# Respacing the late modulation-row chunks in the middle head passes: vector-engine positions and the sync engine's load order

A Trainium2 kernel in raw Bass, reviewed for correctness before it was run.

## The reference

~~~python
import jax, jax.numpy as jnp
from jax import lax
import numpy as np
D_MODEL = 1024
BATCH = 1
SEQ = 1024
DEPTH = 1
GRID_W = 64
CTX_LEN = 256
HGRN_HEADS = 4
HGRN_KEY = 128
HGRN_VAL = 128
HGRN_KDIM = HGRN_HEADS * HGRN_KEY
HGRN_WIDTH = HGRN_HEADS * HGRN_VAL
CONV_WIDTH = D_MODEL - HGRN_WIDTH
CONV_KERNEL = 31
CONV_PAD = CONV_KERNEL // 2
CHUNK = 64
D_FF = (((8 * D_MODEL + 2) // 3 + 255) // 256) * 256
N_MOD = 6
EPS = 1e-6
F_MIN = 1e-30
PROJ_SIZES = (HGRN_KDIM, HGRN_KDIM, HGRN_KDIM, HGRN_WIDTH, HGRN_WIDTH, CONV_WIDTH, CONV_WIDTH)
D_IN = sum(PROJ_SIZES)
kernel_name = "hybrid_hgrn2_conformer_dit_block"
def rms_norm(x, g):
    xf = x.astype(jnp.float32)
    y = xf * lax.rsqrt(jnp.mean(xf * xf, axis=-1, keepdims=True) + EPS)
    return (y * g.astype(jnp.float32)).astype(x.dtype)
def layer_norm(x, g, b):
    xf = x.astype(jnp.float32)
    mu = jnp.mean(xf, axis=-1, keepdims=True)
    var = jnp.mean(jnp.square(xf - mu), axis=-1, keepdims=True)
    y = (xf - mu) * lax.rsqrt(var + EPS)
    return (y * g.astype(jnp.float32) + b.astype(jnp.float32)).astype(x.dtype)
def modulate(x, gain, shift, scale):
    return rms_norm(x, gain) * (1 + scale) + shift
def split_proj(p):
    return jnp.split(p, list(np.cumsum(PROJ_SIZES)[:-1]), axis=-1)
def lower_bound(P, l):
    p = jax.nn.softmax(P.astype(jnp.float32), axis=0)
    return (jnp.cumsum(p, axis=0) - p[0])[l]
def forget_gate(pre, lb):
    s = jax.nn.sigmoid(pre.astype(jnp.float32))
    f = lb + (1 - lb) * s
    one_minus_f = (1 - lb) * (1 - s)
    return one_minus_f, jnp.log(jnp.maximum(f, F_MIN))
def hgrn_inputs(p, lb_f, lb_b):
    B, L = p[0].shape[:2]
    heads = lambda t, d: t.astype(jnp.float32).reshape(B, L, HGRN_HEADS, d)
    q = heads(p[0], HGRN_KEY) * (HGRN_KEY ** -0.5)
    k_f, lf_f = forget_gate(p[1], lb_f)
    k_b, lf_b = forget_gate(p[2], lb_b)
    v = heads(p[3], HGRN_VAL)
    return (q, heads(k_f, HGRN_KEY), heads(k_b, HGRN_KEY), v,
            heads(lf_f, HGRN_KEY), heads(lf_b, HGRN_KEY))
def gla_scan(q, k, v, logf, s0):
    B, L, H, _ = q.shape
    V = v.shape[-1]
    n = L // CHUNK
    to_chunks = lambda t: t.reshape(B, n, CHUNK, H, t.shape[-1]).transpose(1, 0, 3, 2, 4)
    mask = jnp.tril(jnp.ones((CHUNK, CHUNK), bool))[:, :, None]
    def step(S, inp):
        qc, kc, vc, gc = inp
        b = jnp.cumsum(gc, axis=2)
        o_inter = jnp.einsum('bhtk,bhkv->bhtv', qc * jnp.exp(b), S)
        diff = b[:, :, :, None, :] - b[:, :, None, :, :]
        decay = jnp.where(mask, jnp.exp(jnp.where(mask, diff, 0.0)), 0.0)
        A = jnp.einsum('bhtk,bhtsk,bhsk->bhts', qc, decay, kc)
        o = o_inter + jnp.einsum('bhts,bhsv->bhtv', A, vc)
        b_last = b[:, :, -1:, :]
        S_new = (jnp.exp(b_last[:, :, 0, :])[..., None] * S
                 + jnp.einsum('bhsk,bhsv->bhkv', kc * jnp.exp(b_last - b), vc))
        return S_new, o
    S, o = lax.scan(step, s0, (to_chunks(q), to_chunks(k), to_chunks(v), to_chunks(logf)))
    o = o.transpose(1, 0, 3, 2, 4).reshape(B, L, H, V)
    return o, S
def hgrn_bidir(q, k_f, k_b, v, lf_f, lf_b, s0_f, s0_b):
    flip = lambda t: jnp.flip(t, axis=1)
    o_f, s_f = gla_scan(q, k_f, v, lf_f, s0_f)
    o_b, s_b = gla_scan(flip(q), flip(k_b), flip(v), flip(lf_b), s0_b)
    return o_f + flip(o_b), s_f, s_b
def hgrn_readout(o, p_g, onorm_g):
    B, L = o.shape[:2]
    y = o * lax.rsqrt(jnp.mean(o * o, axis=-1, keepdims=True) + EPS) * onorm_g.astype(jnp.float32)
    y = y.reshape(B, L, HGRN_WIDTH) * jax.nn.silu(p_g.astype(jnp.float32))
    return y.astype(p_g.dtype)
def conv_branch(p_a, p_b, dw_w, dw_b, ln_g, ln_b, rows):
    u = p_a * jax.nn.sigmoid(p_b)
    B, L, C = u.shape
    seqs = u.reshape(B * rows, L // rows, C)
    y = lax.conv_general_dilated(seqs, dw_w.reshape(CONV_KERNEL, 1, C).astype(u.dtype),
                                 window_strides=(1,), padding=[(CONV_PAD, CONV_PAD)],
                                 dimension_numbers=('NWC', 'WIO', 'NWC'),
                                 feature_group_count=C)
    y = y.reshape(B, L, C) + dw_b
    return jax.nn.silu(layer_norm(y, ln_g, ln_b))
def mixer_output(o, p, rows, w_out, onorm_g, dw_w, dw_b, ln_g, ln_b):
    a = hgrn_readout(o, p[4], onorm_g)
    b = conv_branch(p[5], p[6], dw_w, dw_b, ln_g, ln_b, rows)
    return jnp.concatenate([a, b], axis=-1) @ w_out
def swiglu(h, wg, wu, wd):
    return (jax.nn.silu(h @ wg) * (h @ wu)) @ wd
def setup_inputs(seed: int = 0) -> dict:
    key = jax.random.key(seed)
    ks = jax.random.split(key, 24)
    f32 = jnp.float32
    nrm = lambda k, shape, s: jax.random.normal(k, shape, f32) * s
    gain = lambda k, shape: 1.0 + 0.05 * jax.random.normal(k, shape, f32)
    return {
        "x": nrm(ks[0], (BATCH, SEQ, D_MODEL), 1.0),
        "c": nrm(ks[1], (BATCH, D_MODEL), 1.0),
        "ctx": nrm(ks[2], (BATCH, CTX_LEN, D_MODEL), 1.0),
        "c_ctx": nrm(ks[3], (D_MODEL,), 1.0),
        "w_mod": nrm(ks[4], (DEPTH, D_MODEL, N_MOD * D_MODEL), 0.5 * D_MODEL ** -0.5),
        "b_mod": nrm(ks[5], (DEPTH, N_MOD * D_MODEL), 0.02),
        "pre_mix_g": gain(ks[6], (DEPTH, D_MODEL)),
        "post_mix_g": gain(ks[7], (DEPTH, D_MODEL)),
        "pre_ffn_g": gain(ks[8], (DEPTH, D_MODEL)),
        "post_ffn_g": gain(ks[9], (DEPTH, D_MODEL)),
        "w_in": nrm(ks[10], (DEPTH, D_MODEL, D_IN), D_MODEL ** -0.5),
        "w_out": nrm(ks[11], (DEPTH, D_MODEL, D_MODEL), D_MODEL ** -0.5),
        "hgrn_lb_fwd": nrm(ks[12], (DEPTH, HGRN_KDIM), 1.0),
        "hgrn_lb_bwd": nrm(ks[13], (DEPTH, HGRN_KDIM), 1.0),
        "hgrn_onorm_g": gain(ks[14], (DEPTH, HGRN_VAL)),
        "conv_dw_w": nrm(ks[15], (DEPTH, CONV_KERNEL, CONV_WIDTH), CONV_KERNEL ** -0.5),
        "conv_dw_b": nrm(ks[16], (DEPTH, CONV_WIDTH), 0.02),
        "conv_ln_g": gain(ks[17], (DEPTH, CONV_WIDTH)),
        "conv_ln_b": nrm(ks[18], (DEPTH, CONV_WIDTH), 0.02),
        "ffn_w_gate": nrm(ks[19], (DEPTH, D_MODEL, D_FF), D_MODEL ** -0.5),
        "ffn_w_up": nrm(ks[20], (DEPTH, D_MODEL, D_FF), D_MODEL ** -0.5),
        "ffn_w_down": nrm(ks[21], (DEPTH, D_FF, D_MODEL), D_FF ** -0.5),
    }
def reference(x, c, ctx, c_ctx, w_mod, b_mod, pre_mix_g, post_mix_g, pre_ffn_g, post_ffn_g,
              w_in, w_out, hgrn_lb_fwd, hgrn_lb_bwd, hgrn_onorm_g, conv_dw_w, conv_dw_b,
              conv_ln_g, conv_ln_b, ffn_w_gate, ffn_w_up, ffn_w_down):
    B, L, _ = x.shape
    rows = L // GRID_W
    zero_state = jnp.zeros((B, HGRN_HEADS, HGRN_KEY, HGRN_VAL), jnp.float32)
    sc = jax.nn.silu(c)
    scc = jax.nn.silu(c_ctx)[None]
    xc = ctx
    for l in range(DEPTH):
        last = l == DEPTH - 1
        mx = jnp.split((sc @ w_mod[l] + b_mod[l])[:, None, :], N_MOD, axis=-1)
        mc = jnp.split((scc @ w_mod[l] + b_mod[l])[:, None, :], N_MOD, axis=-1)
        lb_f = lower_bound(hgrn_lb_fwd, l)
        lb_b = lower_bound(hgrn_lb_bwd, l)
        px = split_proj(modulate(x, pre_mix_g[l], mx[0], mx[1]) @ w_in[l])
        pc = split_proj(modulate(xc, pre_mix_g[l], mc[0], mc[1]) @ w_in[l])
        oc, s_f, s_b = hgrn_bidir(*hgrn_inputs(pc, lb_f, lb_b), zero_state, zero_state)
        ox, _, _ = hgrn_bidir(*hgrn_inputs(px, lb_f, lb_b), s_f, s_b)
        mix_x = mixer_output(ox, px, rows, w_out[l], hgrn_onorm_g[l], conv_dw_w[l],
                             conv_dw_b[l], conv_ln_g[l], conv_ln_b[l])
        x = x + mx[2] * rms_norm(mix_x, post_mix_g[l])
        hx = swiglu(modulate(x, pre_ffn_g[l], mx[3], mx[4]), ffn_w_gate[l], ffn_w_up[l], ffn_w_down[l])
        x = x + mx[5] * rms_norm(hx, post_ffn_g[l])
        if not last:
            mix_c = mixer_output(oc, pc, 1, w_out[l], hgrn_onorm_g[l], conv_dw_w[l],
                                 conv_dw_b[l], conv_ln_g[l], conv_ln_b[l])
            xc = xc + mc[2] * rms_norm(mix_c, post_mix_g[l])
            hc = swiglu(modulate(xc, pre_ffn_g[l], mc[3], mc[4]), ffn_w_gate[l], ffn_w_up[l], ffn_w_down[l])
            xc = xc + mc[5] * rms_norm(hc, post_ffn_g[l])
    return x
_drawn_inputs = setup_inputs
def setup_inputs(seed=0):
    import zlib
    import numpy as np
    out = dict(_drawn_inputs(seed))
    spreads = {}
    factors = {'ctx': 8.0,
     'c_ctx': 8.0,
     'post_mix_g': 3.716,
     'pre_ffn_g': 2.999,
     'post_ffn_g': 3.787,
     'hgrn_onorm_g': 5.134,
     'conv_dw_b': 7.192,
     'conv_ln_g': 4.607,
     'conv_ln_b': 21.7}
    for name, (base, spread) in spreads.items():
        noise = np.random.default_rng([zlib.crc32(name.encode()), seed]).standard_normal(out[name].shape)
        drawn = base * np.exp(spread * noise) if base else spread * noise
        out[name] = __import__('jax').numpy.asarray(drawn.astype(out[name].dtype))
    for name, factor in factors.items():
        out[name] = (out[name] * factor).astype(out[name].dtype)
    return out
~~~

## The kernel before

This version passed the check below.

Parts that the change does not touch are left out, as marked.

~~~python
from contextlib import ExitStack
import numpy as np
import concourse.bass as bass
from concourse import mybir
F32 = mybir.dt.float32
F32R = mybir.dt.float32r
U8 = mybir.dt.uint8
ALU = mybir.AluOpType
ACT = mybir.ActivationFunctionType
P = 128
DM = 1024
KT = DM // P
SEQ = 1024
CTX = 256
TOK = CTX + SEQ
XT, CT = SEQ // P, CTX // P
NT = XT + CT
HEADS = 4
GRID = 64
ROWS = SEQ // GRID
TAPS = 31
PAD = TAPS // 2
DFF = 2816
FT = DFF // P
EPS = 1e-6
F_MIN = 1e-30
BANK = 512
LEVELS = 7
TORD = list(range(CT, NT)) + list(range(CT))
GROUPS = [range(0, 4), range(4, 8), range(8, 10)]
XBANK = [0, 1, 2, 4, 6, 3, 5, 7] + [3 + r % 5 for r in range(16)]
R_C, R_CC, R_BM, R_PREM, R_PREF, R_POSTM, R_POSTF, R_LBF, R_LBB, R_DWB, R_LNG, R_LNB, R_ON = (
    0, 8, 16, 64, 72, 80, 88, 96, 100, 104, 108, 112, 116)
NVEC = 117
TILES = [("b", 3072), ("a", 2560), ("ff", 512), ("fb", 1024), ("q", 0), ("g", 2048), ("v", 1536)]
NTILE = len(TILES)
UNITS = [(p, kind, n) for p, (kind, _) in enumerate(TILES)
         for n in range(3 if kind in ("ff", "fb", "v") else 2)]
UNITS.insert(-1, (NTILE - 1, "vt", 0))
UNITS += [(NTILE - 1, "vt", 1), (NTILE - 1, "vt", 2)]
NUNIT = len(UNITS)
GRING = 3
GEMM_BY = ["dve" if k in ("g", "a") else "act" for _, k, _ in UNITS]
SCAN = 3
USES = [("level", l, hf) for l in range(LEVELS + 1) for hf in range(2)]
_scan = [[("turn", g, d) for d in range(2)] for g in range(SCAN)], [[("outer", g, d) for d in range(2)] for g in range(SCAN)]
USES += _scan[0][0]
for _g in range(SCAN):
    USES += _scan[1][_g]
    if _g + 1 < SCAN:
        USES += _scan[0][_g + 1]
USES += [("o", 0, 0), ("o", 1, 0), ("ssq", 0, 0), ("rb", 0, 0), ("rb", 1, 0)]
NUSE = len(USES)
LRING, LBASE = 5, 3
USE_BY = ["act" if u[0] in ("turn", "ssq") or u[:2] == ("level", 0) else "dve" for u in USES]
def ordinal(by, i):
    return by[:i].count(by[i])
def ring_wait(by, ring, i):
    n = len(by)
    j = i - ring if i >= ring else max(k for k in range(n) if k % ring == i % ring)
    return by[j], ordinal(by, j), 0 if i >= ring else 1
LEVEL_AT = [0, 1, 2, 3, 4, 5, 6, 7]
TURN_AT, OUTER_AT = 8, 9
OUT_AT = 12
PE_STEPS = [[] for _ in UNITS]
for _i, _u in enumerate(USES):
    _at = {"level": LEVEL_AT[_u[1] % 8], "turn": TURN_AT + _u[1], "outer": OUTER_AT + _u[1], "o": OUT_AT,
           "ssq": OUT_AT + 1, "rb": OUT_AT + 2}[_u[0]]
    PE_STEPS[_at].append(_i)
CHUNKS_FIRST = [3, 3, 2, 2, 2, 2, 2]
CHUNK_LATE = [(0, 1), (1, 0), (1, 1), (2, 1)]
NLATE = len(CHUNK_LATE)
TAPS_FIRST = [0, 0, 0, 0, 2, 2, 2, 2, 2, 2, 3, 3, 3, 3, 2, 2, 2, 0, 0, 0]
TAPS_AFTER = [0, 0, 0, 0, 1, 1, 1, 1, 3, 2, 4, 1, 6, 3, 3, 3, 0, 1, 0, 0]
assert sum(TAPS_FIRST) == sum(TAPS_AFTER) == TAPS - 1
assert sum(CHUNKS_FIRST) == 2 * KT and 2 * NLATE == KT
WO_ORDER = [0, 1, 2, 4, 5, 6, 7, 3]
CAT_ORDER = [(k, hf) for hf in range(2) for k in range(4, 8)]
EARLY = [0, 1, 2]
PARTS = [(t, n) for t in (4, 5, 0, 1, 2, 3, 6, 7) for n in range(2)]
PART_STEPS = {2: 3, 3: 2, 4: 1, 5: 1, 6: 2, 7: 4, 8: 3}
TAIL, TAIL_AT = [("sum", 0), ("sum", 1)], [0, 0]
NORM_AT = {4: ("var", 0), 5: ("rb", 0), 9: ("var", 1), 10: ("rb", 1)}
for _u in range(2, OUT_AT + 2):
    _n = sum(v for k, v in PART_STEPS.items() if k < _u)
    _at = [NORM_AT[_u]] if _u in NORM_AT else []
    _at += [("part",) + p for p in PARTS[_n:_n + PART_STEPS.get(_u, 0)]]
    _at += {OUT_AT: [("gate", 0), ("gate", 1)]}.get(_u, [])
    _at += {9: [("rest", 0, 0), ("rest", 0, 1)], 10: [("rest", 1, 0), ("rest", 1, 1)],
            11: [("rest", 2, 0)], OUT_AT + 1: [("rest", 2, 1)]}.get(_u, [])
    TAIL += _at
    TAIL_AT += [_u] * len(_at)
TAIL_BY = ["held" if u == ("sum", 1) else "dve" if u[0] in ("sum", "rb", "rest") else "act" for u in TAIL]
TAIL_BANK = [0, 2]
for _u in TAIL_AT[2:]:
    TAIL_BANK.append(1 - (len(TAIL_BANK) % 2) if _u < 8 else (len(TAIL_BANK) + 2) % 3)
LAST_EARLY = TAIL.index(("part",) + PARTS[-1])
def taps_after(after, u):
    return range(sum(after[:u]), sum(after[:u + 1]))
N_GACT, N_GDVE = GEMM_BY.count("act"), GEMM_BY.count("dve")
N_UACT, N_UDVE = USE_BY.count("act"), USE_BY.count("dve")
NK = LEVELS + 1
NSTATE = 2 * 3 * SCAN
BODY_STEPS = 41
NGROUP = FT // 2
def scan_chunk(d, n):
    if d == 0:
        return n
    return CT - 1 - n if n < CT else NT - 1 - (n - CT)
def last_unit(p):
    return max(u for u, (q, kind, _) in enumerate(UNITS) if q == p and kind != "vt")
def kernel_program(nc, x, ctx, w_mod, w_in, w_out, ffn_w_gate, ffn_w_up, ffn_w_down,
                   conv_dw_w, vectors, ident_in, masks_in, out):
    with ExitStack() as es:
        free = [(nc.sbuf_base + 31) // 32 * 32]
        spot = {}
        def sb(name, shape, dt=F32, offset=None):
            if offset is None:
                offset = free[0]
                free[0] += (int(np.prod(shape[1:])) * (1 if dt == U8 else 4) + 31) // 32 * 32
            spot[name] = offset
            return nc.alloc_sbuf_tensor_at(name, shape, dt, offset=offset)
        RAW = 3
        def align(to):
            free[0] = (free[0] + to - 1) // to * to
        def slots(name, places, dt=F32R):
            return [sb(f"{name}{'abcdef'[i]}", [P, 2, DM], dt, offset=o) for i, o in enumerate(places)]
        align(512)
        RAW0 = free[0]
        RING = [RAW0, RAW0 + 8192, RAW0 + 16384]
        ring = slots("ring", RING)
        ring_in = slots("ringin", RING, F32)
        free[0] = RAW0 + 28672
        ident = sb("ident", [P, P])
        masks = sb("masks", [P, LEVELS, P], U8)
        vec = sb("vec", [P, NVEC])
        taps = sb("taps", [P, 4, TAPS])
        mod = sb("mod", [P, 6, KT, 2])
        gain = sb("gain", [P, KT, 2])
        gain2 = sb("gain2", [P, KT])
        gate = sb("gate", [P, 2, KT])
        silc = sb("silc", [P, KT, 32])
        sel = sb("sel", [P, 2, 2])
        silt = sb("silt", [P, 2, KT])
        lb = sb("lb", [P, 3, 8])
        lbt = sb("lbt", [P, 3, 8])
        ones = sb("ones", [P, P])
        eps = sb("eps", [P, 1])
        ss = sb("ss", [P, 2, NT])
        rr = sb("rr", [P, 2, NT])
        hss = sb("hss", [P, 2, XT])
        lss = sb("lss", [P, 2, XT])
        align(512)
        hT = sb("hT", [P, 2, KT, TOK], F32R)
        A0 = spot["hT"]
        cat = sb("cat", [P, 8, SEQ])
        W0 = free[0]
        F = sb("F", [P, 2, TOK])
        K = sb("K", [P, 2, TOK])
        Q = sb("Q", [P, 2, SEQ])
        qraw = sb("qraw", [P, SEQ])
        T = sb("T", [P, 2, TOK // 2])
        V = sb("V", [P, NT, P])
        AT = sb("AT", [P, SEQ])
        S = sb("S", [P, 2, XT, P])
        KC = sb("KC", [P, SEQ], offset=spot["S"])
        KTok = sb("KTok", [P, 2, 3, P])
        free[0] += 1024
        conv_u = sb("conv_u", [P, SEQ])
        assert free[0] <= nc.sbuf_usable_end, (free[0], nc.sbuf_usable_end)
        xst = sb("xst", [P, NT, DM], offset=W0)
        xfull = sb("xfull", [P, 4, BANK], offset=W0 + 40960)
        vrow = sb("vrow", [P, P], offset=W0 + 49152)
        trow = sb("trow", [P, 4 * P], offset=W0 + 49152 + 512)
        junk = sb("junk", [P, DM], offset=W0 + 49152 + 2560)
        mask32 = sb("mask32", [P, LEVELS, P], offset=W0 + 49152 + 2560 + 4096)
        mraw = sb("mraw", [P, KT, DM], offset=spot["cat"])
        mrow = sb("mrow", [P, 2, BANK], offset=A0 + 32768)
        macc = sb("macc", [P, 2, DM], offset=spot["K"])
        vT = sb("vT", [P, 2, BANK], offset=RAW0 + RAW * 2 * DM * 4)
        diag = sb("diag", [P, 8, P], offset=RAW0 + RAW * 2 * DM * 4)
        arena = sb("arena", [P, 28 * DM], offset=A0)
        cat_hi_t = sb("cathi", [P, 8, DM], F32R, offset=A0)
        cat_lo_t = sb("catlo", [P, 8, DM], F32R, offset=spot["cat"])
        sig_t = sb("sigt", [P, 8, DM], offset=A0)
        WO_AT = {0: A0 + 32768, 1: A0 + 40960, 2: A0 + 49152, 3: A0 + 49152, 4: A0 + 57344, 5: A0 + 65536,
                 6: A0 + 73728, 7: RAW0 + 20480}
        wo_t = [sb(f"wo{k}", [P, 2, DM], F32R, offset=WO_AT[k]) for k in range(KT)]
        wo_in = [sb(f"woin{k}", [P, 2, DM], offset=WO_AT[k]) for k in range(KT)]
        PART_AT = [spot["conv_u"]] + [RAW0 + 4096 * i for i in range(5)] + [W0, W0 + 4096]
        part = [sb(f"part{t}", [P, DM], offset=PART_AT[t]) for t in range(XT)]
        mixt = sb("mixt", [P, DM], offset=W0 + 43008)
        x2t = sb("x2t", [P, KT, P], offset=W0 + 47104)
        Gb = sb("Gb", [P, DM], offset=W0 + 51200)
        junkm = sb("junkm", [P, DM], offset=W0 + 55296)
        row_acc = sb("rowacc", [P, DM], offset=W0 + 47104)
        row_raw = [sb(f"rowraw{i}", [P, DM], offset=o) for i, o in enumerate((W0 + 55296, spot["conv_u"]))]
        h2f = sb("h2f", [P, KT, P], offset=spot["conv_u"])
        h2Ta = sb("h2Ta", [P, 2, KT, BANK], F32R, offset=W0 + 10240)
        SLOTS = [A0 + 32768, A0 + 40960, RAW0, RAW0 + 8192, RAW0 + 16384, W0]
        slot = [sb(f"slot{i}", [P, 2, DM], F32R, offset=o) for i, o in enumerate(SLOTS)]
        slot_raw = [sb(f"slotraw{i}", [P, 2, DM], offset=o) for i, o in enumerate(SLOTS)]
        mid = sb("mid", [P, 2, 2, 2, SEQ], F32R, offset=A0 + 49152)
        mid32 = sb("mid32", [P, 2, BANK], offset=W0 + 43008)
        sgm = sb("sgm", [P, 2, BANK], offset=RAW0 + 24576)
        xres = sb("xres", [P, XT, DM], offset=W0 + 10240)
        junk2 = sb("junk2", [P, DM], offset=RAW0)
        yg = sb("yg", [P, 2, DM], offset=RAW0 + 8192)
        def h2T(hf, q, k):
            if hf == 0:
                return h2Ta[:, q, k, :]
            return (cat_hi_t if q == 0 else cat_lo_t)[:, k, 0:BANK]
        def h2_block(t, q):
            sl = slice((t % 4) * P, (t % 4 + 1) * P)
            return h2Ta[:, q, :, sl] if t < 4 else (cat_hi_t if q == 0 else cat_lo_t)[:, :, sl]
        def y_half(t, hf):
            return view(arena, t * DM + BANK + hf * 20 * DM, [(1, BANK)])
        def y_row(t):
            return view(arena, t * DM + BANK, [(20 * DM, 2), (1, BANK)])
        def halves(a):
            return a.rearrange("p (h n) -> p h n", h=2)
        def last(n):
            return isinstance(n, int) and n == NGROUP - 1
        def down_slot(n, j):
            return j if last(n) else 4 + j
        def gu_at(n, pos):
# ... lines 227 to 229 left out
        bank = [es.enter_context(nc.psum_tensor(f"bank{i}", [P, BANK], F32)) for i in range(8)]
        x1_dram = nc.dram_tensor("x1_scratch", [SEQ, DM], F32, kind="Internal").ap()
        def sem(name):
            return es.enter_context(nc.semaphore(name))
# ... lines 234 to 240 left out
        slot_in = [sem(f"slot_in{i}") for i in range(6)]
        wo_sem = [sem(f"wo_in{i}") for i in range(KT)]
        out_done = [sem(f"out_done{i}") for i in range(XT)]
        pe_cols, cols_done, sil_sig, lb_exp = sem("pe_cols"), sem("cols_done"), sem("sil_sig"), sem("lb_exp")
        mod_full, mod_row, mod_turned, mod_done = (sem("mod_full"), sem("mod_row"), sem("mod_turned"),
                                                   sem("mod_done"))
        chunk_in, mod_used = [sem(f"chunk_in{i}") for i in range(6)], sem("mod_used")
        x_root, xn_ready, xp_full = sem("x_root"), sem("xn_ready"), sem("xp_full")
        x_hi, x_full = sem("x_hi"), sem("x_full")
        lo_dve, lo_pool, late_in = sem("lo_dve"), sem("lo_pool"), sem("late_in")
        row_in, gate_ready = [sem(f"row_in{i}") for i in range(2)], sem("gate_ready")
        w_hi, w_lo = sem("w_hi"), sem("w_lo")
        gemm_full, gemm_act, gemm_dve, g_sig = sem("gemm_full"), sem("gemm_act"), sem("gemm_dve"), sem("g_sig")
        use_full, use_act, use_dve = sem("use_full"), sem("use_act"), sem("use_dve")
        k_ready, kc_ready, q_ready, k_sum = sem("k_ready"), sem("kc_ready"), sem("q_ready"), sem("k_sum")
        state_done, sq_ready, rs_ready, conv_done = sem("state_done"), sem("sq_ready"), sem("rs_ready"), sem("conv_done")
        tail_full, tail_act, tail_dve = sem("tail_full"), sem("tail_act"), sem("tail_dve")
        ln_centred, ln_square, ln_sum = sem("ln_centred"), sem("ln_square"), sem("ln_sum")
        ln_root, ln_rstd, ln_normed, ln_sig, ln_out = (sem("ln_root"), sem("ln_rstd"), sem("ln_normed"),
                                                       sem("ln_sig"), sem("ln_out"))
        cat_hi, cat_lo, o_hi, o_lo = sem("cat_hi"), sem("cat_lo"), sem("o_hi"), sem("o_lo")
        last_hi, last_lo, mix_sum = sem("last_hi"), sem("last_lo"), sem("mix_sum")
        g_full, g_done = sem("g_full"), sem("g_done")
        mix_full, mix_root, mix_done, x1_root = sem("mix_full"), sem("mix_root"), sem("mix_done"), sem("x1_root")
        h2_used = sem("h2_used")
        x2_ready, h2_full, h2_free, h2_hi, h2_lo = (sem("x2_ready"), sem("h2_full"), sem("h2_free"),
                                                    sem("h2_hi"), sem("h2_lo"))
        f_hi, f_lo, split_free = sem("f_hi"), sem("f_lo"), sem("split_free")
        gu_full, gu_sig, gu_free, mid_hi, mid_lo = (sem("gu_full"), sem("gu_sig"), sem("gu_free"),
                                                    sem("mid_hi"), sem("mid_lo"))
        down_full, down_free, gu_part = sem("down_full"), sem("down_free"), sem("gu_part")
        y_root, y_gated, y_done = sem("y_root"), sem("y_gated"), sem("y_done")
        dve_step, act_step = sem("dve_step"), sem("act_step")
        class Steps:
            def __init__(self, eng, s):
                self.eng, self.s, self.base, self.n = eng, s, 0, 0
            def __call__(self, ins):
                self.n += 1
                ins.then_inc(self.s, 1)
                return self.n
            def wait(self, n=None):
                self.eng.wait_ge(self.s, self.base + (self.n if n is None else n))
        def view(t, offset, dims):
            a = t[:]
            return bass.AP(a.tensor, a.offset + offset, [list(a.ap[0])] + [list(d) for d in dims])
        def first(s):
            return isinstance(s, int) and s == 0
        def cat_tile(i):
            return cat[:, bass.ds(i, 1), :].rearrange("p o n -> p (o n)")
        def tap_views(h, n):
            k = n + (n >= PAD)
            t0, t1 = max(0, PAD - k), GRID - max(0, k - PAD)
            out = cat_tile(h + 4).rearrange("p (r c) -> p r c", c=GRID)[:, :, t0:t1]
            src = conv_u[:].rearrange("p (r c) -> p r c", c=GRID)[:, :, t0 + k - PAD:t1 + k - PAD]
            return out, src, tap_weight(h, k)
        def tap_weight(h, k):
            return (taps[:, h, k:k + 1] if isinstance(h, int) else
                    taps[:, bass.ds(h, 1), k:k + 1].rearrange("p o n -> p (o n)"))
        xf = x.rearrange("b (t p) d -> (b t) p d", p=P)
        cf = ctx.rearrange("b (t p) d -> (b t) p d", p=P)
        outf = out.rearrange("b (t p) d -> (b t) p d", p=P)
        wm = w_mod.rearrange("l (k p) (m n) -> (l m) k p n", p=P, m=6)
        win = w_in.rearrange("l (k p) n -> (l p) k n", p=P)
        wo = w_out.rearrange("l (k p) n -> (l k) p n", p=P)
        wg = ffn_w_gate.rearrange("l (k p) n -> (l p) k n", p=P)
        wu = ffn_w_up.rearrange("l (k p) n -> (l p) k n", p=P)
        wd = ffn_w_down.rearrange("l (k p) n -> (l k) p n", p=P)
        MODS = [1, 0, 2, 3, 4, 5]
        CHUNK_AT = [1, 2, 5, 6, 7]
        NCH = len(CHUNK_AT)
        SLOT = [0, 1, 2, 0, 1, 2, 1]
        SLOT_TILES = [[p for p in range(NTILE) if SLOT[p] == r] for r in range(RAW)]
        def head_fill(s, p):
            mine = SLOT_TILES[SLOT[p]]
            return s * len(mine) + (mine.index(p) + 1)
        def ffn_rounds(eng, body):
            body(0, 0)
            body(1, 1)
            with eng.Fori(0, (NGROUP - 3) // 2) as r:
                body(r * 2 + 2, 0)
                body(r * 2 + 3, 1)
            body(NGROUP - 1, (NGROUP - 1) % 2)
        def gu_no(n, j):
            return j if first(n) else n * 6 + (j - 2)
        def down_no(n, j):
            if last(n):
                return 6 * NGROUP - 2 + j
            return n * 6 + (8 + j)
        def x_part(i):
            g, k = i // KT, i % KT
            t0, n = TORD[GROUPS[g][0]] * P, len(GROUPS[g]) * P
            a = 1 if g == 2 else 0
            return (slice(t0, t0 + n), bank[XBANK[i]][:, 0:n], xfull[:, i % 4, 0:n],
                    gain[:, k, a:a + 1], mod[:, 0, k, a:a + 1])
        block = es.enter_context(nc.Block())
        @block.sync
        def _(sp):
            sp.dma_start(vrow[0:NVEC, :], vectors).then_inc(small_in, 16)
            sp.dma_start(trow[0:TAPS, :], conv_dw_w.rearrange("l t n -> (l t) n")).then_inc(small_in, 16)
            sp.dma_start(ident[:], ident_in).then_inc(small_in, 16)
            sp.dma_start(mask32[:], masks_in).then_inc(small_in, 16)
            def load_x(t):
                n = TORD[t]
                sp.dma_start(xst[:, t, :], cf[n] if n < CT else xf[n - CT]).then_inc(x_in[t], 16)
            def load_mod(n):
                for k in range(KT):
                    if n:
                        sp.wait_ge(mod_full, (n - 1) * KT + k + 1)
                    sp.dma_start(mraw[:, k, :], wm[MODS[n], k]).then_inc(mod_in[k], 16)
            def load_chunk(c):
                if c < NCH:
                    sp.wait_ge(mod_full, 2 * KT)
                else:
                    sp.wait_ge(mod_used, c - NCH + 2)
                sp.dma_start(mraw[:, CHUNK_AT[c % NCH], :], wm[MODS[2 + c // KT], c % KT]).then_inc(chunk_in[c % NCH], 16)
            def load_tile(s, p):
                col = (s - 1) * P + (P + TILES[p][1])
                mine = SLOT_TILES[SLOT[p]]
                k = mine.index(p)
                if k:
                    sp.wait_ge(gemm_full, s * NUNIT + (last_unit(mine[k - 1]) + 1))
                elif not first(s):
                    sp.wait_ge(gemm_full, s * NUNIT + (last_unit(mine[-1]) + 1 - NUNIT))
                sp.dma_start(ring_in[SLOT[p]][:, 1, :].rearrange("p (k n) -> p k n", k=KT),
                             win[:, :, bass.ds(col, P)]).then_inc(raw_in[SLOT[p]], 16)
            def load_late(s, k):
                sp.wait_ge(mod_used, s * NLATE + (2 * KT + 1 - NLATE + k))
                sp.dma_start(mraw[:, 7, :].rearrange("p (o n) -> p o n", o=1),
                             wm[4, bass.ds(sp.snap(s * NLATE + (k - NLATE)), 1)].rearrange("o p n -> p o n")
                             ).then_inc(late_in, 16)
            def load_row(k):
                if k < 2:
                    sp.wait_ge(h2_lo if k else x1_root, XT)
                else:
                    sp.wait_ge(mod_used, 3 * KT + k)
                sp.dma_start(row_raw[k % 2][:], wm[5, k]).then_inc(row_in[k % 2], 16)
            load_mod(0)
            for t in range(4):
                load_x(t)
            load_tile(0, 0)
            load_mod(1)
            load_tile(0, 1)
            for t in range(4, NT):
                load_x(t)
            load_tile(0, 2)
            for c in range(2 * KT):
                if c in (11, 15):
                    load_tile(0, c // 4 + 1)
                load_chunk(c)
            load_tile(0, 5)
            load_tile(1, 0)
            load_tile(0, 6)
            with sp.Fori(1, HEADS - 1) as s:
                load_tile(s, 1)
                load_tile(s, 2)
                for k in range(2):
                    load_late(s, k)
                load_tile(s, 3)
                for k in range(2, NLATE):
                    load_late(s, k)
                for p in range(4, NTILE):
                    load_tile(s, p)
                load_tile(s + 1, 0)
            for p in range(1, NTILE):
                load_tile(HEADS - 1, p)
            sp.wait_ge(gemm_full, HEADS * NUNIT)
            for k in WO_ORDER[:-1]:
                sp.dma_start(wo_in[k][:, 1, :], wo[k]).then_inc(wo_sem[k], 16)
            def load_ffn(i, n, kind):
                row = n * 2 + int(kind[1])
                at = row if kind[0] == "d" else row * P
                at = at if isinstance(at, int) else sp.snap(at)
                if kind[0] == "d":
                    sp.dma_start(slot_raw[i][:, 1, :].rearrange("p (o n) -> p o n", o=1),
                                 wd[bass.ds(at, 1)].rearrange("o p n -> p o n")).then_inc(slot_in[i], 16)
                else:
                    w = wg if kind[0] == "g" else wu
                    sp.dma_start(slot_raw[i][:, 1, :].rearrange("p (k n) -> p k n", k=KT),
                                 w[:, :, bass.ds(at, P)]).then_inc(slot_in[i], 16)
            GU = ["g0", "u0", "g1", "u1"]
            sp.wait_ge(tail_full, LAST_EARLY + 1)
            sp.dma_start(wo_in[3][:, 1, :], wo[3]).then_inc(wo_sem[3], 16)
            for j in range(2):
                load_ffn(j, 0, GU[j])
            for t in range(XT + 2):
                if t < XT:
                    if t >= 3:
                        sp.wait_ge(x1_store[t % 3], 16 * (t // 3))
                        sp.wait_ge(x2_ready, t - 2)
                    sp.dma_start(y_row(t % 3), halves(xf[t])).then_inc(x1_in[t % 3], 16)
                if t >= 2:
                    sp.wait_ge(mix_done, t - 1)
                    sp.dma_start(halves(x1_dram[(t - 2) * P:(t - 1) * P, :]),
                                 y_row((t - 2) % 3)).then_inc(x1_store[(t - 2) % 3], 16)
                if t == 4:
                    load_ffn(2, 0, GU[2])
                if t == 5:
                    sp.wait_ge(mix_done, 5)
                    load_ffn(3, 0, GU[3])
            sp.wait_ge(mix_full, 2 * XT)
            for j in range(2):
                load_ffn(4 + j, 0, f"d{j}")
            def round_loads(n, par):
                if isinstance(n, int) and n == 1:
                    for k in range(KT):
                        load_row(k)
                if not last(n):
                    for j in range(4):
                        sp.wait_ge(gu_full, n * 8 + (j + 5 if first(n) else 4 * (j // 2) + 3 + j % 2))
                        load_ffn(j, n + 1, GU[j])
                else:
                    sp.wait_ge(gu_full, n * 8 + 4)
                    for j in range(2):
                        load_ffn(j, n, f"d{j}")
                if not first(n) and not last(n):
                    sp.wait_ge(down_full, n * 16)
                    for j in range(2):
                        load_ffn(4 + j, n, f"d{j}")
            ffn_rounds(sp, round_loads)
            for t in range(3):
                sp.wait_ge(x1_store[t], 16 * len(range(t, XT, 3)))
            sp.wait_ge(gu_full, 8 * NGROUP)
            for t in range(XT):
                sp.dma_start(xres[:, t, :], x1_dram[t * P:(t + 1) * P, :]).then_inc(res_in[t], 16)
            for t in range(XT - 1):
                sp.wait_ge(y_done, t + 1)
                sp.dma_start(outf[t], xres[:, t, :]).then_inc(out_done[t], 16)
            for hf in range(2):
                sl = slice(hf * BANK, (hf + 1) * BANK)
                sp.wait_ge(y_done, XT + hf)
                sp.dma_start(outf[XT - 1][:, sl], xres[:, XT - 1, sl]).then_inc(out_done[XT - 1], 16)
            for t in range(XT - 1):
                sp.wait_ge(out_done[t], 16)
            sp.wait_ge(out_done[XT - 1], 32)
        @block.tensor
        def _(pe):
            def mm(o, l, r, start, stop):
                return pe.matmul(o, l, r, start=start, stop=stop, skip_group_check=True)
            def product(o, a, b, start, stop):
                mm(o, a[0], b[0], start, False)
                mm(o, a[0], b[1], False, False)
                return mm(o, a[1], b[0], False, stop)
            pe.wait_ge(small_in, 16 * 4)
            pe.transpose(bank[0][:, 0:NVEC], vrow[0:NVEC, :], ident[0:NVEC, 0:NVEC]).then_inc(pe_cols, 1)
            for j in range(4):
                ins = pe.transpose(bank[1][:, j * TAPS:(j + 1) * TAPS], trow[0:TAPS, j * P:(j + 1) * P],
                                   ident[0:TAPS, 0:TAPS])
            ins.then_inc(pe_cols, 1)
            def mod_step(n, k):
                b0, bt = LBASE + 2 * n, 7
                if k < KT:
                    pe.wait_ge(mod_in[k], 16 * (n + 1))
                    for q in range(2):
                        g = 32 * (2 * (k % 2) + q)
                        ins = mm(bank[b0][g:g + 32, :], silc[:, k, :], mraw[:, k, q * BANK:(q + 1) * BANK],
                                 k < 2, k >= KT - 2)
                    ins.then_inc(mod_full, 1)
                else:
                    pe.wait_ge(mod_row, n + 1)
                    if n:
                        pe.wait_ge(mod_done, n)
                    for j in range(KT):
                        c0 = n * 2 * KT + 2 * j
                        ins = mm(bank[bt][:, c0:c0 + 2], mrow[:, n % 2, (j % 4) * P:(j % 4 + 1) * P], sel[:, j // 4, :], True, True)
                    ins.then_inc(mod_turned, 1)
            def mod_sum(n, src, out):
                pe.wait_ge(mod_used, (n - 1) * KT + 1)
                for j in range(KT):
                    ins = mm(out[:, j:j + 1], src[:, j * P:(j + 1) * P], ones[:, 0:1], True, True)
                ins.then_inc(mod_turned, 1)
            def turn_x(i):
                g, k = i // KT, i % KT
                if k == 0:
                    pe.wait_ge(xn_ready, GROUPS[g][-1] + 1)
                if i == 5:
                    pe.wait_ge(mod_done, 2)
                earlier = [j for j in range(i) if XBANK[j] == XBANK[i]]
                if earlier:
                    pe.wait_ge(x_hi, earlier[-1] + 1)
                    pe.wait_ge(x_full, earlier[-1] + 1)
                for c, t in enumerate(GROUPS[g]):
                    ins = mm(bank[XBANK[i]][:, c * P:(c + 1) * P], xst[:, t, k * P:(k + 1) * P], diag[:, t % 8, :],
                             True, True)
                ins.then_inc(xp_full, 1)
            pe.wait_ge(cols_done, 2)
            for k in range(KT + 1):
                mod_step(0, k)
            for k in range(KT + 1):
                mod_step(1, k)
                if k == 3:
                    for i in range(5):
                        turn_x(i)
            def wait_bank(by, ring, i, s, act_sem, dve_sem):
                who, k, ago = ring_wait(by, ring, i)
                n = by.count(who)
                pe.wait_ge(act_sem if who == "act" else dve_sem, s * n + ((1 - ago) * n + k + 1))
            def project(s, u):
                p, kind, n = UNITS[u]
                b = bank[u % GRING]
                if n == 0 and kind != "vt":
                    pe.wait_ge(w_lo, s * NTILE + (p + 1))
                wait_bank(GEMM_BY, GRING, u, s, gemm_act, gemm_dve)
                def w(k):
                    return [ring[SLOT[p]][:, q, k * P:(k + 1) * P] for q in range(2)]
                if kind == "vt":
                    v = UNITS.index((p, "v", n))
                    pe.wait_ge(gemm_act, s * N_GACT + (N_GACT + ordinal(GEMM_BY, v) + 1))
                    for t in range(min(4, NT - 4 * n)):
                        ins = pe.transpose(b[:, t * P:(t + 1) * P], vT[:, n % 2, t * P:(t + 1) * P], ident[:])
                else:
                    t0 = n * BANK if kind in ("ff", "fb", "v") else CTX + n * BANK
                    wd_ = min(BANK, TOK - t0)
                    for k in range(KT):
                        if first(s) and u in (0, 1, 4):
                            i = (u + 1) // 2 * KT + k
                            pe.wait_ge(lo_pool if i % 2 else lo_dve, i // 2 + 1)
                        ins = product(b[:, 0:wd_], w(k), [hT[:, q, k, t0:t0 + wd_] for q in range(2)],
# ... lines 558 to 789 left out
        def _(act):
# ... lines 791 to 888 left out
            def act_body(s, gemm, rec, more):
                for u in range(NUNIT):
                    p, _, n = UNITS[u]
                    if u == 0 and not first(s):
                        head_hi(s, 1)
                    if u == last_unit(NTILE - 2):
                        head_hi(s, NTILE - 1)
                    evac(s, u)
                    if u == last_unit(NTILE - 2) + 2 and more:
                        head_hi(s + 1, 0)
                    if n == 0 and 1 <= p < NTILE - 1 and p != NTILE - 2:
                        head_hi(s, p + 1)
                    if rec:
# ... lines 902 to 1108 left out
        def _(pool):
            def lo_part(lo, full, hi):
                return pool.tensor_tensor(lo, full, hi.bitcast(F32), ALU.subtract)
            def head_lo(s, p):
                pool.wait_ge(w_hi, s * NTILE + (p + 1))
                lo_part(ring[SLOT[p]][:, 1], ring_in[SLOT[p]][:, 1], ring[SLOT[p]][:, 0]).then_inc(w_lo, 1)
            for g in range(3):
                if g < 2:
                    head_lo(0, g)
                for i in range(g * KT + 1, (g + 1) * KT, 2):
                    sl, _, full, _, _ = x_part(i)
                    pool.wait_ge(x_full, i + 1)
                    lo_part(hT[:, 1, i % KT, sl], full, hT[:, 0, i % KT, sl]).then_inc(lo_pool, 1)
            for p in range(2, NTILE):
                head_lo(0, p)
            with pool.Fori(1, HEADS) as s:
                for p in range(NTILE):
                    head_lo(s, p)
            def wo_lo(i):
# ... lines 1128 to 1159 left out
        def _(dve):
# ... lines 1161 to 1217 left out
            def late_chunk(s, k):
                dve.wait_ge(late_in, s * (16 * NLATE) + 16 * (k + 1 - NLATE))
                dve.wait_ge(mod_used, s * NLATE + (2 * KT + 1 - NLATE + k))
                w = silc[:, bass.ds(s * NLATE + (k - NLATE), 1), 0:1].rearrange("p o n -> p (o n)")
                dve.scalar_tensor_tensor(cat[:, 3], mraw[:, 7, :], w, cat[:, 3], ALU.mult, ALU.add).then_inc(mod_used, 1)
            def row_chunk(k):
# ... lines 1224 to 1407 left out
            def dve_body(s, rec, taps, more):
                for u in range(NUNIT):
                    take(s, u)
                    if rec:
                        rec_step(s - 1, u, 0)
                        if more and (u, 0) in CHUNK_LATE:
                            late_chunk(s, CHUNK_LATE.index((u, 0)))
                    if UNITS[u][1:] == ("a", 1):
                        conv_start(s)
                    for n in taps_after(taps, u):
                        conv_tap(s, n)
                    if rec:
                        rec_step(s - 1, u, 1)
                        if u == 1 and not more:
                            mod_take(4, bank[LBASE + LRING - 1])
                        if more and (u, 1) in CHUNK_LATE:
                            late_chunk(s, CHUNK_LATE.index((u, 1)))
                    else:
                        for c in taps_after(CHUNKS_FIRST, u):
# ... lines 1427 to 1659 left out
MATRICES = ["x", "ctx", "w_mod", "w_in", "w_out", "ffn_w_gate", "ffn_w_up", "ffn_w_down", "conv_dw_w"]
VECTORS = ["c", "c_ctx", "b_mod", "pre_mix_g", "pre_ffn_g", "post_mix_g", "post_ffn_g", "hgrn_lb_fwd",
# ... lines 1662 to 1672 left out
def kernel(**inputs):
# ... lines 1674 to 1677 left out
    args = [nc.dram_tensor(n, list(a.shape), mybir.dt.from_np(a.dtype), kind="ExternalInput").ap()
            for n, a in arrays.items()]
    args.append(nc.dram_tensor("out", [1, SEQ, DM], F32, kind="ExternalOutput").ap())
# ... lines 1681 to 1683 left out
~~~

## The change

Eight rows of one modulation matrix are streamed during head passes 1 and 2, four per pass, each multiplied by its `silc` scalar and added into `cat[:, 3]`. The change moves the four vector-engine steps of a pass from units 0 to 2 to the ends of units 2, 3, 13 and 18. It interleaves the four row loads with the weight-tile loads to match. The crowded start of each pass is relieved.

~~~diff
--- before.py
+++ after.py
@@ -67,9 +67,9 @@
     _at = {"level": LEVEL_AT[_u[1] % 8], "turn": TURN_AT + _u[1], "outer": OUTER_AT + _u[1], "o": OUT_AT,
            "ssq": OUT_AT + 1, "rb": OUT_AT + 2}[_u[0]]
     PE_STEPS[_at].append(_i)
 CHUNKS_FIRST = [3, 3, 2, 2, 2, 2, 2]
-CHUNK_LATE = [(0, 1), (1, 0), (1, 1), (2, 1)]
+CHUNK_LATE = [(2, 1), (3, 1), (13, 1), (18, 1)]
 NLATE = len(CHUNK_LATE)
 TAPS_FIRST = [0, 0, 0, 0, 2, 2, 2, 2, 2, 2, 3, 3, 3, 3, 2, 2, 2, 0, 0, 0]
 TAPS_AFTER = [0, 0, 0, 0, 1, 1, 1, 1, 3, 2, 4, 1, 6, 3, 3, 3, 0, 1, 0, 0]
 assert sum(TAPS_FIRST) == sum(TAPS_AFTER) == TAPS - 1
@@ -392,15 +392,16 @@
             load_tile(0, 6)
             with sp.Fori(1, HEADS - 1) as s:
                 load_tile(s, 1)
                 load_tile(s, 2)
-                for k in range(2):
-                    load_late(s, k)
+                load_late(s, 0)
                 load_tile(s, 3)
-                for k in range(2, NLATE):
-                    load_late(s, k)
-                for p in range(4, NTILE):
-                    load_tile(s, p)
+                load_late(s, 1)
+                load_late(s, 2)
+                load_tile(s, 4)
+                load_tile(s, 5)
+                load_tile(s, 6)
+                load_late(s, 3)
                 load_tile(s + 1, 0)
             for p in range(1, NTILE):
                 load_tile(HEADS - 1, p)
             sp.wait_ge(gemm_full, HEADS * NUNIT)
~~~

## The check

The check is the build for the chip, then a run in the instruction-level simulator with its race detector on. The run must end, and the outputs must be finite and agree with the reference within bounds. The ways it can end:

A. it passes
B. a data race: two accesses to the same memory (SBUF, PSUM or DRAM) that nothing orders, a PSUM bank conflict among them
C. a semaphore race: a wait that different increments can meet, or an increment or clear that is not ordered with a wait and can change what the wait sees
D. deadlock or hang: instructions wait on each other for ever, whether the build finds the cycle, the simulator stops, or the run times out
E. NaN or inf turns up in an output or on the way
F. wrong values: finite, but they differ from the reference by more than the check allows
G. a read of memory that was never written or still holds another tile's data, or an access out of bounds
H. the build refuses the kernel: no space, an operand or instruction that the hardware rules do not allow, or a check of the builder such as low-precision accumulation
I. the chip stops the program with an error

## The review, before the run

**Unit numbering.** `UNITS` has 20 entries: b 0-1, a 2-3, ff 4-6, fb 7-9, q 10-11, g 12-13, v0 14, v1 15, vt0 16, v2 17, vt1 18, vt2 19. All four new positions exist and have half 1. They are taken by `if more and (u, 1) in CHUNK_LATE` with indices 0 to 3 in rising order. Four chunks run in each of passes 1 and 2, and `2 * NLATE == KT` still holds.

**Row buffer `mraw[:, 7, :]`.** It has one slot. SP waits for `mod_used` at s*4+13+k, which is 17 to 20 for s=1 and 21 to 24 for s=2. `load_chunk` implies that `mod_used` counts one plus the chunks consumed, so it is 17 after the sixteen first chunks. Each load therefore follows the read of the previous row. DVE waits for `late_in` at 16, 32, 48, 64 and then 80 to 128. Only one late DMA is ever in flight, so no other increment can meet a wait.

**The same bytes as `cat[:, 7]`.** The row now stays resident through most of a pass, where it used to be gone after unit 2. `conv_start(s)` writes `cat_tile(s + 4)`, which is row 5 or 6 in these passes. Row 7 is first written as a convolution row in pass 3, after the last chunk at (2, 18). In pass 3 row 7 holds convolution output from unit 3 on. The shared body therefore cannot use it as scratch there, which covers the new residency.

**Accumulator `cat[:, 3]`.** It was already live from pass 1 to the start of pass 3. Each addition waits for its predecessor through `mod_used`. PE's `mod_sum` for n=4 waits for (4-1)*8+1 = 25, which now arrives at (2, 18). DVE takes the result at `u == 1 and not more`, in pass 3. The order of additions is unchanged, so the values are too.

**Hazards that the old positions may have hidden.** Pass 3 runs the same recurrence code with no late chunk. The recurrence therefore likely does not need the removed self-waits.

**Deadlock, the main risk.** SP is in order, so every tile behind a late load inherits its DVE wait.
- Late 0 of pass s needs DVE at (s-1, 18), or for s=1 the last of the sixteen first chunks in pass 0. It precedes tile 3, which ACT wants at (s, 4) through `head_hi(s, p + 1)`. DVE one pass back needs nothing from there.
- Late 1 and late 2 need DVE at (s, 2) and (s, 3). Tile 4 sits behind them and ACT needs it at (s, 7).
- Late 3 needs DVE at the end of (s, 13). Tile (s+1, 0) is behind it and ACT blocks on that tile at unit 15 (`last_unit(NTILE - 2) + 2`). This closes a cycle only if DVE at 13 needs ACT at 15 or later. The g units need ACT work at 12 and 13. The `ssq` evacuation is at 13. Tile 6, needed by `head_hi(s, NTILE - 1)` at 13, is loaded before late 3.
- DVE at (s, 2) waits for late 0, behind tiles 1 and 2, which need `gemm_full` 20s-2 and 20s-6, both in the previous pass.
- DVE at (s, 3) waits for late 1, behind tile 3, which needs 20s+2.
- DVE at (s, 13) waits for late 2, which needs only late 1's use.
- DVE at (s, 18) waits for late 3, behind tile 6, which needs 20s+12.
- PE's wait for 25 sits in pass 3 or just before it. DVE at (2, 18) needs only PE work of pass 2.

**Ring slots.** The relative order of the tile loads is unchanged and each keeps its own `gemm_full` wait. The `raw_in`, `w_hi` and `w_lo` counts are untouched.

**Later rows.** `load_row(k)` for k ≥ 2 waits for 24+k, and the total before it is still 25.

**Build.** The same four `sp.snap` calls and four dynamic `silc` slices are emitted. No shape, dtype or allocation changes.

**Least trusted place.** This is tile (s+1, 0) behind late 3, because ACT at unit 15 now depends on DVE at 13 and the recurrence code is not shown. The unit-by-unit schedule (`PE_STEPS`, `OUT_AT`) gives DVE no reason to look two units ahead.

Chances: A 92%, B 2%, C 1%, D 3%, E 0.3%, F 1%, G 0.4%, H 0.2%, I 0.1%.

Forecast: A

## The result

The version passed the check. It also gave the right result on a Trainium2 chip.

## An earlier try

An earlier version of this change deadlocked:

~~~text
DeadlockException: Deadlock detected!
simulate(): machine quiescent with 7 timeline(s) still parked — deadlock:
  core 0 I-2004: parked on SemWait { wait: SyncWait { sync_type: semaphore, id: 185, ant_name: Some("w_lo"), wait_mode: sem_ge_reg, wait_value: None, wait_reg: Some("PE_tmp_2000") }, receive_overhead_ns: 12 }
  core 0 I-5681: parked on SemWait { wait: SyncWait { sync_type: semaphore, id: 120, ant_name: Some("raw_in1"), wait_mode: sem_ge_reg, wait_value: None, wait_reg: Some("Activation_tmp_5678") }, receive_overhead_ns: 8 }
  core 0 I-5683: parked on DeviceAcquire { device: Engine { engine: Activation, component: WAIT_STAGE }, role: OTHER, parts: DeviceParts { mask: 65535, mode: 0 } }
  core 0 I-6509: parked on SemWait { wait: SyncWait { sync_type: semaphore, id: 184, ant_name: Some("w_hi"), wait_mode: sem_ge_reg, wait_value: None, wait_reg: Some("Pool_tmp_6506") }, receive_overhead_ns: 35 }
  core 0 I-6510: parked on DeviceAcquire { device: Engine { engine: Pool, component: WAIT_STAGE }, role: OTHER, parts: DeviceParts { mask: 65535, mode: 0 } }
[cut]
~~~

From that version to this one:

~~~diff
--- before.py
+++ after.py
@@ -393,20 +393,20 @@
             with sp.Fori(1, HEADS - 1) as s:
                 load_tile(s, 1)
                 load_tile(s, 2)
                 load_late(s, 0)
                 load_tile(s, 3)
                 load_late(s, 1)
                 load_late(s, 2)
                 load_tile(s, 4)
                 load_tile(s, 5)
+                load_tile(s, 6)
                 load_late(s, 3)
-                load_tile(s, 6)
                 load_tile(s + 1, 0)
             for p in range(1, NTILE):
                 load_tile(HEADS - 1, p)
             sp.wait_ge(gemm_full, HEADS * NUNIT)
             for k in WO_ORDER[:-1]:
                 sp.dma_start(wo_in[k][:, 1, :], wo[k]).then_inc(wo_sem[k], 16)
             def load_ffn(i, n, kind):
                 row = n * 2 + int(kind[1])
                 at = row if kind[0] == "d" else row * P
~~~

## Which parts matter

Each of these was run through the same check:

- the change without its part at lines 71 to 71 (from `CHUNK_LATE = [(0, 1), (1, 0), (1, 1), (2, 1)]`) of the kernel before: deadlocked ("DeadlockException: Deadlock detected! / simulate(): machine quiescent with 6 timeline(s) still parked — deadlock: /   core 0 I-1537: parked on SemWait { wait: SyncWait { sync_type: semaphore, id: 194, ant_name: Some("kc_ready"), wait_mode: sem_ge_reg, wait_value: None, wait_reg: Some("PE_tmp_1533") }, receive_overhead_ns: 12 }")
- the change without its part at lines 396 to 402 (from `for k in range(2):`) of the kernel before: deadlocked ("DeadlockException: Deadlock detected! / simulate(): machine quiescent with 20 timeline(s) still parked — deadlock: /   core 0 I-1776: parked on DeviceAcquire { device: Engine { engine: PE, component: WAIT_STAGE }, role: OTHER, parts: DeviceParts { mask: 65535, mode: 0 } }")

## Why

**What decides it.** SP issues in order, so every tile behind a late load inherits that load's wait on `mod_used`. That wait ends only when DVE has consumed the previous row. The schedule can run only if DVE can reach the releasing chunk without work that needs a tile queued behind that load.

**Tile 6 against late 3, where the order of two lines decides.** Late 3 waits for `mod_used` at s*4+16, so for chunk 2, which DVE now does at the end of unit 13. ACT asks for tile 6 through `head_hi(s, NTILE - 1)` at `u == last_unit(NTILE - 2)`, which is unit 13, and that call stands before `evac(s, u)`. The final order puts `load_tile(s, 6)` ahead of `load_late(s, 3)`, so tile 6 waits for `gemm_full` at 20s+12 and for the loads ahead of it, of which the last late one, late 2, is released by chunk 1 at the end of unit 3.

The earlier try had the two lines the other way round. In code order, ACT's request opens unit 13 and DVE's chunk 2 closes it. ACT waited for tile 6, tile 6 stood behind late 3, and late 3 waited for DVE. The dump shows ACT parked on `raw_in1`, the semaphore of the slot that tiles 1, 4 and 6 share, with Pool on `w_hi` and PE on `w_lo` behind it. Moving that one line cured it. That DVE needs ACT's work of unit 13 is inferred: `evac` and `take` are left out.

**Tiles 4 to 6 and the old load order.** With the new chunk positions and the old order, late 3 stands ahead of tiles 4, 5 and 6. PE needs tile 4 for units 10 and 11, and those come before units 12 and 13, which DVE must take before it reaches chunk 2. So late 3 waits for DVE, DVE for PE, PE for tile 4, and tile 4 for SP. That run deadlocked.

**Old chunk positions with the new order.** Chunk 3 would stand at the end of unit 2 and need late 3, which is behind tile 6 and so behind PE's unit 11. PE cannot get there: unit 6 reuses the bank of unit 3, an `a` unit that DVE evacuates, and DVE is still at unit 2. The run deadlocked with PE on `kc_ready`.

**Tile (s+1, 0) behind late 3.** ACT asks for it after `evac` of unit 15, two units past chunk 2. The pass shows that DVE reaches the end of unit 13 without it.

**Row and accumulator.** `mraw[:, 7, :]` is refilled only after its last use, and each `late_chunk` waits on `late_in` and then on `mod_used`. The second wait also orders successive additions into `cat[:, 3]`, though the first already implies it, since SP held that load for the same count of `mod_used`. The Trainium skill's VectorE page says that the drain alone does not make a read after a write on one engine safe, so a reader should check that such an order remains. The row shares bytes with `cat[:, 7]`, which, going by `cat_tile(h + 4)` in `tap_views`, the convolution first writes in pass 3, after the chunk at (2, 18). PE's wait for `mod_used` at 25 still matches 1+16+8.

**Not settled.** Where PE calls `mod_sum` for the fifth matrix is left out. No run shows whether the change saves time.

## On a chip

This version gave the right result on a Trainium2 chip, so what remains open is other timings, which nothing shown measures. By the code, every late load waits for the previous row's use, so two transfers never share `late_in` in flight. That is the case in which the Trainium skill's page "DMA: Bandwidth & Descriptors" says a count can be met before the data has landed.

## The review in hindsight

The forecast was right, and it rested on following each wait through SP's order. The deciding step was "Tile 6, needed by `head_hi(s, NTILE - 1)` at 13, is loaded before late 3." The earlier try, with those two lines swapped, deadlocked there.

The review gave the least trust to tile (s+1, 0), which ACT wants two units after chunk 2. That was fair, since it is the tile that stands directly behind late 3 in this order. The review noted the place of tile 6 without saying how much hung on it. Tile 6 is ahead of late 3 here, but behind it there would be no slack: ACT asks for it at the top of unit 13 and chunk 2 sits at the end of the same unit. The printed `act_body` shows this, since `head_hi(s, NTILE - 1)` comes before `evac(s, u)`.

The line "The g units need ACT work at 12 and 13" was stated as fact, though the bodies of `evac` and `take` are left out and the printed hint is the name `g_sig`. The earlier deadlock agrees with it.

The two sides were checked together but never against each other's old form. The runs with a part left out show that neither half of the change stands alone.

## What to carry to other kernels

When a load that waits for a consumer moves within an in-order issue queue, list every load behind it and the point where each is first needed, and compare that point with where the consumer releases the queue. Within one step, check whether the request stands before or after the release: in this kernel swapping two load lines made the difference between a pass and a deadlock. Move the consuming positions and the issue order together, since either half alone deadlocked here.
